# A change to a kernel

A Trainium2 kernel in raw Bass. Each change is traced through the code before it is run; then its result is given, and at the end why.

## The inputs

From the reference program:

~~~python
D_MODEL = 1024
BATCH = 1
SEQ = 512
DEPTH = 1
GRID_W = 64
CTX_LEN = 256
RMS_EPS = 1e-6
D_MIX = 2 * D_MODEL
HEAD_DIM = 64
SSD_WIDTH = D_MIX // 2
SSD_HEADS = SSD_WIDTH // HEAD_DIM
SSD_GROUPS = 4
SSD_HPG = SSD_HEADS // SSD_GROUPS
SSD_STATE = 128
SSD_CONV = 5
SSD_CHUNK = 128
SSD_CONV_DIM = SSD_WIDTH + 2 * SSD_GROUPS * SSD_STATE
HY_WIDTH = D_MIX - SSD_WIDTH
HY_HEADS = HY_WIDTH // HEAD_DIM
HY_ORDER = 2
HY_SHORT = 3
HY_EMB = 33
HY_BANDS = (HY_EMB - 1) // 2
HY_HIDDEN = 64
HY_TARGET = 1e-2
HY_FAST_DECAY = 0.3
HY_SLOW_DECAY = 1.5
HY_MAX_DECAY = math.log(HY_TARGET) / HY_FAST_DECAY
HY_MIN_DECAY = math.log(HY_TARGET) / HY_SLOW_DECAY
PEER_HEADS = 8
PEER_KEYS = 128
PEER_EXPERTS = PEER_KEYS * PEER_KEYS
PEER_TOPK = 16
PEER_DKEY = 256
PEER_BLOCK = 128
OFF_XBC = SSD_WIDTH
OFF_DT = OFF_XBC + SSD_CONV_DIM
OFF_HY = OFF_DT + 2 * SSD_HEADS
D_IN_PROJ = OFF_HY + (HY_ORDER + 1) * HY_WIDTH
DEPTH_2 = 2
N_EVEN = (DEPTH_2 + 1) // 2
N_ODD = DEPTH_2 // 2
def setup_inputs(seed=0):
    out = dict(first_inputs(seed))
    for name, value in second_inputs(seed + 1).items():
        if name != "x":
            out[name + "_2"] = value
    return out
def setup_inputs(seed=0):
    import zlib
    import numpy as np
    out = dict(_drawn_inputs(seed))
    spreads = {}
    factors = {'ssd_d': 2.803}
    for name, (base, spread) in spreads.items():
        noise = np.random.default_rng([zlib.crc32(name.encode()), seed]).standard_normal(out[name].shape)
        drawn = base * np.exp(spread * noise) if base else spread * noise
        out[name] = jnp.asarray(drawn.astype(out[name].dtype))
    for name, factor in factors.items():
        out[name] = (out[name] * factor).astype(out[name].dtype)
    return out
~~~

## The kernel

This version passes the check below. Parts that the changes do not touch are left out, as marked.

~~~python
import concourse.bass as bass
from concourse import mybir
from contextlib import ExitStack
import numpy as np
F32 = mybir.dt.float32
F32R = mybir.dt.float32r
U32 = mybir.dt.uint32
ALU = mybir.AluOpType
ACT = mybir.ActivationFunctionType
AX = mybir.AxisListType
class Queues:
    def __init__(self, nc, ctx):
        self.nc, self.ctx = nc, ctx
        self.q = {e: [] for e in ("tensor", "vector", "scalar", "gpsimd", "sync")}
        self.sems, self.count = {}, {}
        self.seen = {e: {} for e in self.q}
        self.pend = {e: {} for e in self.q}
        for e in ("tensor", "vector", "scalar", "gpsimd"):
            self.sem(e)
    def sem(self, name):
        if name not in self.sems:
            self.sems[name] = self.ctx.enter_context(self.nc.semaphore("s_" + name))
            self.count[name] = 0
        return self.sems[name]
# ... lines 25 to 40 left out
    def op(self, eng, fn, deps, inc=True):
        self._waits(eng, deps)
        if not inc:
            self.q[eng].append(("o", fn, None, 0))
            return None
        self.count[eng] += 1
        self.q[eng].append(("o", fn, self.sems[eng], 1))
        return (eng, self.count[eng])
    def V(self, fn, *deps):
        return self.op("vector", fn, deps)
    def A(self, fn, *deps):
        return self.op("scalar", fn, deps)
    def G(self, fn, *deps):
        return self.op("gpsimd", fn, deps)
    def P(self, fn, *deps, inc=True):
        return self.op("tensor", fn, deps, inc)
    def D(self, out, in_, name, *deps, eng="sync"):
        self.sem(name)
        self._waits(eng, deps)
        self.count[name] += 16
        self.q[eng].append(("o", lambda e: e.dma_start(out, in_), self.sems[name], 16))
        return (name, self.count[name])
    def barrier(self, *engines):
        for e in engines or ("tensor", "vector", "scalar", "gpsimd"):
            for s in ("tensor", "vector", "scalar", "gpsimd"):
                if self.count[s]:
                    self.pend[e][s] = self.count[s]
    def emit(self):
        block = self.ctx.enter_context(self.nc.Block())
        def run(e, items):
            for it in items:
                if it[0] == "w":
                    e.wait_ge(it[1], it[2])
                elif it[2] is None:
                    it[1](e)
                else:
                    it[1](e).then_inc(it[2], it[3])
# ... lines 78 to 82 left out
RS, RW = 3, 3
RAW = ("w_mod",)
PRM_COLS = [
# ... lines 86 to 92 left out
CST_COLS = [("ident", 128), ("ones", 128), ("bd64", 128), ("triF", 128), ("triB", 128), ("mask2", 512),
            ("lev", 768), ("reset", 512), ("iota128", 128), ("iota16", 16), ("one1", 1)]
def layout(cols):
    at, out = 0, {}
    for name, n in cols:
        out[name] = (at, n)
        at += n
    return out, at
PRM, NPRM = layout(PRM_COLS)
CST, NCST = layout(CST_COLS)
def stream_order(stages):
    out = []
    if "first" in stages:
        out += [("w_mod", 0, 48), ("w_in", 0, 48), ("w_out", 0, 16)]
    if "peer" in stages:
        out += [("wq", 0, 16)]
        for g in range(17):
            out += [("pu", 8 * g, 8)] * (g < 16) + [("pv", 8 * g - 8, 8)] * (g > 0)
    if "even" in stages:
        out += [("f1i0", 0, 44), ("f1o0", 0, 22), ("ev", 0, 24), ("evo", 0, 8), ("f2i0", 0, 44), ("f2o0", 0, 22)]
    if "odd" in stages:
        out += [("f1i1", 0, 44), ("f1o1", 0, 22), ("od", 0, 25), ("odo", 0, 8), ("f2i1", 0, 44), ("f2o1", 0, 22)]
    return out
class Program:
    def __init__(self, nc, T, stages, dumps=None):
        self.nc, self.T, self.stages, self.dumps = nc, T, stages, dumps
        self.ctx = ExitStack()
    def al(self, n):
        at = self.top
        self.top += (n + 7) // 8 * 8
        assert self.top <= self.size, (self.top, self.size)
        return at
    def v(self, at, n):
        return self.A[:, at:at + n]
    def window(self, at, n):
        if (at, n) not in self.windows:
            self.windows[at, n] = self.nc.alloc_sbuf_tensor_at(f"R{at}_{n}", [128, n], F32R, offset=self.at0 + 4 * at)
        self.live = [w for w in self.live if w[0] + w[1] <= at or w[0] >= at + n] + [(at, n)]
        return self.windows[at, n][:, :]
    def vr(self, at, n):
        a, m = next(w for w in self.live if w[0] <= at and at + n <= w[0] + w[1])
        return self.windows[a, m][:, at - a:at - a + n]
    def prm(self, name, k=0, n=1):
        return self.v(self.prm0 + PRM[name][0] + k, n)
    def cst(self, name, k=0, n=None):
        at, m = CST[name]
        return self.v(self.cst0 + at + k, m if n is None else n)
    def bank(self):
        b = self.nb
        self.nb = (self.nb + 1) % 8
        assert not self.busy[b], "bank in use"
        self.busy[b] = True
        return b
    def done(self, b, *toks):
        self.busy[b] = False
        self.free[b] = list(toks)
    def load_unit(self, u):
        if u < len(self.units):
            name, i = self.units[u]
            s = u % RS
            self.loaded[u] = self.Q.D(self.v(self.st0 + 1024 * s, 1024), self.T[name][i], f"st{s}", self.st_free.get(u - RS))
    def split_units(self, upto):
        while self.next_split <= upto and self.next_split in self.loaded:
            u = self.next_split
            self.next_split += 1
            if self.units[u][0] in RAW:
                continue
            st, wr = self.st0 + 1024 * (u % RS), self.wr0 + 2048 * (u % RW)
            t = self.split(self.v(st, 1024), wr, wr + 1024, 1024, self.loaded[u], self.wr_free.get(u - RW))
            self.splitted[u] = t
            self.st_free[u] = t
            self.load_unit(u + RS)
    def split(self, src, hi, lo, n, *deps, hi_eng="scalar", lo_eng="vector"):
        h, l = self.window(hi, n), self.window(lo, n)
        hv = h.bitcast(F32)
        t = self.act(h, src, ACT.Copy, deps) if hi_eng == "scalar" else self.cp(h, src, deps, eng=hi_eng)
        return self.tt(l, src, hv, ALU.subtract, t, eng=lo_eng)
    def released(self, u, tok):
        self.wr_free[u] = tok
        if self.units[u][0] in RAW:
            self.st_free[u] = tok
            self.load_unit(u + RS)
        self.split_units(u + RW)
    def mm(self, out, lhsT, rhs, start, stop, *deps, inc=None):
        return self.Q.P(lambda e: e.matmul(out, lhsT, rhs, start=start, stop=stop), *deps,
                        inc=stop if inc is None else inc)
    def group(self, outs, rhss, K, *deps):
        tok = None
        for k in range(K):
            u, j = divmod(self.cur, 8)
            self.cur += 1
            at = self.wr0 + 2048 * (u % RW) + 128 * j
            hi, lo = self.vr(at, 128), self.vr(at + 1024, 128)
            for i, (o, r) in enumerate(zip(outs, rhss)):
                xh, xl = r(k)
                self.mm(o, hi, xh, k == 0, False, self.splitted[u], deps, inc=False)
                self.mm(o, hi, xl, False, False, inc=False)
                tok = self.mm(o, lo, xh, False, k == K - 1, inc=i == len(outs) - 1 and (k == K - 1 or j == 7))
            if j == 7:
                self.released(u, tok)
        return tok
    def pair(self, at, nt, w=512):
        return lambda k: (self.vr(at + w * k, w), self.vr(at + w * (nt + k), w))
    def tt(self, out, a, b, op, *deps, eng="vector"):
        return self.Q.op(eng, lambda e: e.tensor_tensor(out, a, b, op), deps)
    def ts(self, out, a, s1, op0, s2=None, op1=None, *deps, eng="vector"):
        if op1 is None:
            return self.Q.op(eng, lambda e: e.tensor_scalar(out, a, s1, None, op0), deps)
        return self.Q.op(eng, lambda e: e.tensor_scalar(out, a, s1, s2, op0, op1), deps)
    def stt(self, out, a, s, b, op0, op1, *deps, eng="vector"):
        return self.Q.op(eng, lambda e: e.scalar_tensor_tensor(out=out, in0=a, scalar=s, in1=b, op0=op0, op1=op1), deps)
    def cp(self, out, a, *deps, eng="vector"):
        return self.Q.op(eng, lambda e: e.tensor_copy(out, a), deps)
    def act(self, out, a, f, *deps, bias=0.0, scale=1.0):
        return self.Q.A(lambda e: e.activation(out, a, f, bias=bias, scale=scale), *deps)
    def rec(self, out, a, *deps):
        return self.Q.V(lambda e: e.reciprocal(out, a), *deps)
    def ms(self, out, value, *deps, eng="vector"):
        return self.Q.op(eng, lambda e: e.memset(out, value), deps)
    def tr(self, out, a, *deps, inc=True):
        return self.Q.P(lambda e: e.transpose(out, a, self.cst("ident")), *deps, inc=inc)
    def dump(self, name, ap, *deps):
        if self.dumps is not None:
            self.Q.barrier("gpsimd")
            o = self.nc.dram_tensor("dump_" + name, tuple(ap.shape), F32, kind="ExternalOutput").ap()
            t = self.Q.D(o, ap, "dump", deps, eng="gpsimd")
            for e in ("vector", "scalar", "tensor", "sync"):
                self.Q.pend[e]["dump"] = t[1]
            self.outtok = t
            self.dumps.append("dump_" + name)
    def begin(self):
        nc, ctx = self.nc, self.ctx
        self.Q = Queues(nc, ctx)
# ... lines 226 to 229 left out
        self.PS = [ctx.enter_context(nc.psum_tensor(f"ps{i}", [128, 512], F32)) for i in range(8)]
        self.top, self.nb, self.busy, self.free = 0, 0, [False] * 8, [[] for _ in range(8)]
        self.st0 = self.al(1024 * RS)
        self.wr0 = self.al(2048 * RW)
        self.prm0 = self.al(NPRM)
        self.cst0 = self.al(NCST)
        self.units = [(n, i + j) for n, i, m in stream_order(self.stages) for j in range(m)]
        self.loaded, self.cur, self.next_split = {}, 0, 0
        self.st_free, self.wr_free, self.splitted = {}, {}, {}
        self.tp = self.Q.D(self.v(self.prm0, NPRM), self.T["prm"], "prm", eng="scalar")
        self.tc = self.Q.D(self.v(self.cst0, NCST), self.T["cst"], "cst", eng="scalar")
        for u in range(RS):
            self.load_unit(u)
        self.split_units(RW - 1)
        for e in ("vector", "scalar", "tensor", "gpsimd"):
            self.Q.pend[e].update({"prm": 16, "cst": 16})
        self.MOD = self.al(96)
# ... lines 247 to 251 left out
    def H(self, k):
        return self.v(self.HX + 512 * k, 512)
    def rstd(self, b, n, scale, eps, out, *deps):
        t = self.ts(out, self.PS[b][:, 0:n], scale, ALU.mult, eps, ALU.add, deps)
        self.done(b, t)
        t = self.act(out, out, ACT.Sqrt, t)
        return self.rec(out, out, t)
    def sumsq(self, srcs, n, sq, lhs, deps):
        b = self.bank()
        used = [None, None]
        for k, s in enumerate(srcs):
            q = self.v(sq + 512 * (k % 2), n)
            t = self.act(q, s, ACT.Square, used[k % 2], deps[k] if isinstance(deps, list) and len(deps) == len(srcs) else deps)
            used[k % 2] = self.mm(self.PS[b][:, 0:n], lhs, q, k == 0, k == len(srcs) - 1, t, self.free[b], inc=True)
        return b, used[(len(srcs) - 1) % 2]
    def norm(self, srcs, dsts, n, gains, shifts, eps, wk, deps, mean=False, parts=None):
        ones = self.cst("ones")
        nt = len(srcs)
        if mean:
            b = self.bank()
            for k in range(nt):
                t = self.mm(self.PS[b][:, 0:n], ones, srcs[k], k == 0, k == nt - 1, deps[k], self.free[b])
            nd = [self.stt(dsts[k], self.PS[b][:, 0:n], -1.0 / (128 * nt), srcs[k], ALU.mult, ALU.add, t) for k in range(nt)]
            self.done(b, nd[-1])
            srcs, deps = dsts, nd
        b, t = self.sumsq(srcs, n, wk, ones, deps)
        r = self.v(wk + 1024, n)
        t = self.rstd(b, n, 1.0 / (128 * nt), eps, r, t)
        out = []
        for k in range(nt):
            u = self.stt(dsts[k], srcs[k], gains[k], r, ALU.mult, ALU.mult, t)
            if shifts is not None:
                u = self.act(dsts[k], dsts[k], ACT.Identity, u, bias=shifts[k])
            if parts is not None:
                u = [u, self.split(dsts[k], parts + n * k, parts + n * (nt + k), n, u,
                                   lo_eng="gpsimd" if k % 2 else "vector")]
            out.append(u)
        return out
# ... lines 290 to 303 left out
    def modulation(self):
# ... lines 305 to 308 left out
        ROW = self.al(6144)
# ... lines 310 to 333 left out
    def col(self, i, k):
        return self.v(self.COL + 8 * i + k, 1)
    def mod(self, m, k):
        return self.v(self.MOD + 8 * m + k, 1)
    def first(self):
        Q, PS, T = self.Q, self.PS, self.T
# ... lines 340 to 342 left out
        CHX = self.al(4096)
        mark = self.top
        CHB, CHC = self.al(3072), self.al(2048)
        XTOK, BTOK, XDF, HS = self.al(6144), self.al(3072), self.al(4096), self.al(8192)
        XN = HS
        WKB = self.al(2048)
        WK = self.HX
        DT, AA, AC, DTE, ET, DW, S1, S2, S3 = (self.al(192) for _ in range(9))
        WDT = self.al(256)
        XNC = WKB
# ... lines 353 to 364 left out
        xnd = self.nc.dram_tensor("normed", (128, 4096), F32, kind="Internal").ap()
# ... lines 366 to 369 left out
        def xnc(k):
            return self.vr(WKB + 256 * k, 256), self.vr(XDF + 2048 + 256 * k, 256)
        def xnt(k, tt):
            return self.v(CHX + 512 * k + 128 * tt, 128) if tt < 4 else self.v(BTOK + 256 * k + 128 * (tt - 4), 128)
        b = self.bank()
        for tt in range(6):
            for k in range(8):
                t = self.mm(PS[b][:, 32 * tt:32 * tt + 32], xnt(k, tt), self.v(WDT + 32 * k, 32), k == 0, k == 7, tw, self.free[b])
        d3 = self.v(DT, 192).rearrange("p (c h) -> p c h", c=6)
        def row6(ap):
            return ap.unsqueeze(1).to_broadcast([128, 6, 32])
        t = self.tt(d3, PS[b][:, 0:192].rearrange("p (c h) -> p c h", c=6), row6(self.prm("dt_bias", 0, 32)), ALU.add, t)
        self.done(b, t)
        t = self.softplus(self.v(DT, 192), self.v(S1, 192), self.v(S2, 192), self.v(S3, 192), t)
        ta = self.act(self.v(S1, 32), self.prm("a_log", 0, 32), ACT.Exp, t)
        ta = self.ts(self.v(S1, 32), self.v(S1, 32), -1.0, ALU.mult, None, None, ta)
# ... lines 386 to 400 left out
        PB = WK
        AB = PB + 2 * 776
        z = [self.ms(self.v(PB + 776 * i + a, m), 0.0) for i in range(2) for a, m in ((0, 2), (514, 4), (774, 2))]
        wpb, wab, wxt = [z, z], [None, None], []
        XCT = XDF
# ... lines 406 to 441 left out
        self.dump("btok", self.v(BTOK, 3072))
        def st(d, c):
            return HS + 4096 * d + 1024 * c
        hold = None
        XW = WK
        wxw = [None, None]
        n = 0
        for d, order in ((0, (4, 5, 0, 1, 2)), (1, (5, 4, 3, 2, 1))):
# ... lines 450 to 477 left out
        def x16(at, w):
            return self.v(at, 1024).rearrange("p (h q) -> p h q", h=16)
# ... lines 480 to 487 left out
        EA, DM, CBM = WK, WK + 2048, WKB
        XD = (XDF, XTOK)
        TRI = ("triF", "triB")
# ... lines 491 to 541 left out
        XN = self.al(8192)
        self.xn = self.pair(XN, 8)
        XR = self.al(4096)
        tx = Q.D(self.v(XR, 4096), xnd, "xnr", txs, eng="scalar")
        tn = [self.split(self.v(XR + 512 * k, 512), XN + 512 * k, XN + 4096 + 512 * k, 512, tx) for k in range(8)]
        ZW, SQ, R = WK, WK + 1024, WK + 2048
        wz, wr = [None] * 2, [None, None]
# ... lines 549 to 571 left out
    def to_tok(self, o, dl, dc, t, XTOK, BTOK):
        dst, w, at = (XTOK, 1024, 128 * o) if o < 8 else (BTOK, 512, 128 * (o - 8))
# ... lines 574 to 583 left out
        self.lasttok = (t1, t2)
    def shortconv(self, o, dst, wk, wst, deps=()):
        i = self.sc
        self.sc = (self.sc + 1) % 2
        b = self.bank()
        tok = self.group([self.PS[b][:, :]], [self.xn], 8, self.free[b])
# ... lines 590 to 595 left out
        wst[i] = t
        return t
    def sine(self, x, k, f, *deps):
        t = self.ts(x, x, f, ALU.mult, None, None, deps)
        t = self.ts(k, x, float(1 / (2 * np.pi)), ALU.mult, 12582912.0, ALU.add, t)
        t = self.ts(k, k, 12582912.0, ALU.subtract, None, None, t)
        for part in (6.28125, 0.0019350051879882812, 3.0199159819567e-07):
            t = self.stt(x, k, -part, x, ALU.mult, ALU.add, t)
        t = self.ts(x, x, 3.1415925, ALU.min, -3.1415925, ALU.max, t)
        return self.act(x, x, ACT.Sin, t)
    def hyena(self, OS, low):
        Q, PS, T = self.Q, self.PS, self.T
        VC = self.al(4096)
        UT = self.al(4096)
        WK = self.al(1028)
        XP = self.al(2048)
        self.sc = 0
        z = [self.ms(self.v(WK + 514 * i + a, 1), 0.0) for i in range(2) for a in (0, 513)]
        wst = [z, z]
        xd = self.nc.dram_tensor("factors", (16, 128, 512), F32, kind="Internal").ap()
# ... lines 616 to 635 left out
        HF = self.al(4096)
        YF = self.al(4096)
        assert self.top <= keep
        self.top = keep
        TB = self.al(8192)
        KW = self.al(2048)
# ... lines 642 to 660 left out
        for order in range(2):
# ... lines 662 to 733 left out
        SQ, R = HF, HF + 1024
        self.Q.barrier()
        self.Q.barrier("sync")
        wr = [None, None]
# ... lines 738 to 744 left out
        src = [OS + 512 * k for k in range(8)] + [VC + 512 * k for k in range(8)]
# ... lines 746 to 748 left out
        OP = self.al(16384)
        to = [self.split(self.v(src[k], 512), OP + 512 * k, OP + 8192 + 512 * k, 512, lo_eng="gpsimd" if k % 2 else "vector") for k in range(16)]
        for o in range(8):
            b = self.bank()
            tok = self.group([PS[b][:, :]], [self.pair(OP, 16)], 16, to, self.free[b])
            t = self.stt(self.H(o), PS[b][:, :], self.mod(2, o), self.H(o), ALU.mult, ALU.add, tok, tx)
            self.done(b, t)
# ... lines 756 to 758 left out
    def totok4(self, SRC, DST, o, t):
        b = self.bank()
        for c in range(4):
            t1 = self.tr(self.PS[b][:, 128 * c:128 * c + 128], self.v(SRC + 512 * o + 128 * c, 128), t, self.free[b])
        d3 = self.v(DST, 4096).rearrange("p (c x) -> p c x", c=4)
        self.ut = self.cp(d3[:, :, 128 * o:128 * o + 128], self.PS[b][:, :].rearrange("p (c x) -> p c x", c=4), t1)
        self.done(b, self.ut)
        return self.ut
    def peer(self):
        Q, PS, T = self.Q, self.PS, self.T
        HN = self.HR
        self.top = HN + 8192
        dense = self.top
        ET = self.al(1536)
        mark = self.top
        QT, SK, SC, S2, CA, CB = self.al(8192), self.al(256), self.al(2048), self.al(2048), self.al(2048), self.al(2048)
        V16, I16, IF, SV, CI, CJ, EG, M8 = (self.al(256) for _ in range(8))
        WK = SC
        ts = Q.D(self.v(SK, 256), T["subk"], "subk", eng="scalar")
        nt = self.norm([self.H(k) for k in range(8)], [self.v(CA + 512 * k, 512) for k in range(8)], 512,
                       [self.col(2, k) for k in range(8)], [self.mod(3, k) for k in range(8)], 1e-6, WK, [None] * 8, parts=HN)
        hn = self.pair(HN, 8)
        tq = []
        for o in range(16):
            b = self.bank()
            tok = self.group([PS[b][:, :]], [hn], 8, nt, self.free[b])
            t = self.act(self.v(QT + 512 * o, 512), PS[b][:, :], ACT.Copy, tok)
            self.done(b, t)
            tq.append(t)
        Q.barrier("vector")
        i16u, ciu = self.v(I16, 256).bitcast(U32), self.v(CI, 128).bitcast(U32)
        cju = self.v(CJ, 256).bitcast(U32)
        io = self.cst("iota16").unsqueeze(1).unsqueeze(1).to_broadcast([128, 8, 16, 16])
        tsc = teg = None
        NEG = -3.0e38
        for tt in range(4):
            ss = []
            for q in range(4):
                b = self.bank()
                for r in range(4):
                    o = 4 * q + r
                    tm = self.mm(PS[b][:, 128 * r:128 * r + 128], self.v(QT + 512 * o + 128 * tt, 128),
                                 self.v(SK + 128 * (o % 2), 128), True, True, ts, tq, self.free[b])
                t = self.act(self.v(SC + 512 * q, 512), PS[b][:, :], ACT.Copy, tm, tsc)
                self.done(b, t)
                ss.append(t)
            def top(n, w, src, alt, val, idx, deps):
                S = lambda a, i: self.v(a + w * i, w)
                v8 = lambda i, r: self.v(val + 16 * i + 8 * r, 8)
                x8 = lambda i, r: idx[:, 16 * i + 8 * r:16 * i + 8 * r + 8]
                t1 = [Q.V(lambda e, i=i: e.max(v8(i, 0), S(src, i)), deps) for i in range(n)]
                t2 = [Q.V(lambda e, i=i: e.match_replace(S(alt, i), v8(i, 0), S(src, i), NEG), t1[i]) for i in range(n)]
                t3 = [Q.V(lambda e, i=i: e.max_index(x8(i, 0), v8(i, 0), S(src, i)), t1[i]) for i in range(n)]
                t4 = [Q.V(lambda e, i=i: e.max(v8(i, 1), S(alt, i)), t2[i]) for i in range(n)]
                t5 = [Q.V(lambda e, i=i: e.max_index(x8(i, 1), v8(i, 1), S(alt, i)), t4[i]) for i in range(n)]
                return t5[-1]
            t = top(16, 128, SC, S2, V16, i16u, ss)
            tsc = t
            t = self.cp(self.v(IF, 256), i16u, t)
            v4 = self.v(V16, 256).rearrange("p (h s k) -> p h s k", h=8, s=2)
            ca = self.v(CA, 2048).rearrange("p (h a b) -> p h a b", h=8, a=16)
            cb = self.v(CB, 2048).rearrange("p (h a b) -> p h a b", h=8, a=16)
            t = self.tt(ca, v4[:, :, 0, :].unsqueeze(3).to_broadcast([128, 8, 16, 16]),
                        v4[:, :, 1, :].unsqueeze(2).to_broadcast([128, 8, 16, 16]), ALU.add, t)
            t = top(8, 256, CA, CB, SV, ciu, t)
            u1 = self.ts(cju[:, 0:128], ciu, 4, ALU.logical_shift_right, None, None, t)
            u2 = self.ts(cju[:, 128:256], ciu, 15, ALU.bitwise_and, None, None)
            u3 = self.cp(self.v(M8, 256), cju, u1, u2)
            f4 = self.v(IF, 256).rearrange("p (h s k) -> p h s k", h=8, s=2)
            for s in range(2):
                place = self.v(M8 + 128 * s, 128).rearrange("p (h k) -> p h k", h=8).unsqueeze(3).to_broadcast([128, 8, 16, 16])
                t = self.tt(ca, place, io, ALU.is_equal, u3, te if s else None)
                t = self.tt(ca, ca, f4[:, :, s, :].unsqueeze(2).to_broadcast([128, 8, 16, 16]), ALU.mult, t)
                eg = self.v(EG + 128 * s, 128).rearrange("p (h k) -> p h k", h=8)
                te = Q.V(lambda e, eg=eg: e.tensor_reduce(eg, ca, AX.X, ALU.add), t, teg)
            g3 = self.v(SV, 128).rearrange("p (h k) -> p h k", h=8)
            mx, gg = self.v(CB, 8), self.v(CB + 128, 128).rearrange("p (h k) -> p h k", h=8)
            t = self.tt(gg, g3, g3[:, :, 0:1].to_broadcast([128, 8, 16]), ALU.subtract, te)
            t = self.act(gg, gg, ACT.Exp, t)
            t = Q.V(lambda e: e.tensor_reduce(mx, gg, AX.X, ALU.add), t)
            t = self.rec(mx, mx, t)
            t = self.tt(gg, gg, mx.unsqueeze(2).to_broadcast([128, 8, 16]), ALU.mult, t)
            b = self.bank()
            for s in range(3):
                src = self.v(EG + 128 * s, 128) if s < 2 else self.v(CB + 128, 128)
                tm = self.tr(PS[b][:, 128 * s:128 * s + 128], src, t, te, self.free[b])
            teg = tm
            t = self.act(self.v(ET, 1536).rearrange("p (s t) -> p s t", s=3)[:, :, 128 * tt:128 * tt + 128],
                         PS[b][:, 0:384].rearrange("p (s t) -> p s t", s=3), ACT.Copy, tm)
            self.done(b, t)
            tsc = [tsc, tm]
        tet = t
        Q.barrier()
        Q.barrier("sync")
        self.dump("et", self.v(ET, 1536))
        self.top = mark
        STG, AB = self.al(16384), self.al(4096)
        gd = self.nc.dram_tensor("gates", (8, 128, 8192), F32, kind="Internal").ap()
        io = self.cst("iota128")
        wab, wst, tgw = [None] * 16, [None, None], []
        for t0 in range(0, 512, 4):
            tg = t0 // 64
            stg = self.v(STG + 8192 * (tg % 2), 8192).rearrange("p (j t) -> p t j", j=128)
            b = self.bank()
            for q in range(4):
                t = t0 + q
                i = t % 16
                a1, b1 = self.v(AB + 256 * i, 128), self.v(AB + 256 * i + 128, 128)
                x1 = self.ts(a1, io, self.v(ET + t, 1), ALU.is_equal, self.v(ET + 1024 + t, 1), ALU.mult, wab[i])
                x2 = self.ts(b1, io, self.v(ET + 512 + t, 1), ALU.is_equal, None, None)
                wab[i] = self.mm(PS[b][:, 128 * q:128 * q + 128], a1, b1, True, True, x1, x2, self.free[b])
            o = t0 % 64
            t = self.act(stg[:, o:o + 4, :], PS[b][:, :].rearrange("p (t j) -> p t j", t=4), ACT.Copy, wab[i], wst[tg % 2])
            self.done(b, t)
            if t0 % 64 == 60:
                t = Q.D(gd[tg], self.v(STG + 8192 * (tg % 2), 8192), f"gw{tg % 2}", t)
                wst[tg % 2] = t
                tgw.append(t)
        self.top = dense
        OUT, TM, GB, AC = self.al(4096), self.al(1024), self.al(6144), self.al(16384)
        Q.barrier("sync", "scalar", "vector", "tensor")
        gv = gd.rearrange("g i x -> i g x")
        wg, rg = {}, {}
        def load_g(n):
            if n < 32:
                wg[n] = Q.D(self.v(GB + 2048 * (n % 3), 2048).rearrange("p (g x) -> p g x", g=8), gv[:, :, 256 * n:256 * n + 256],
                            f"gr{n % 3}", tgw, rg.get(n - 3))
        for n in range(3):
            load_g(n)
        ta, wv, wtm = {}, [None, None], [None, None]
        for g in range(17):
            if g < 16:
                ta[g] = []
                for j in range(8):
                    n, jj = 2 * g + j // 4, j % 4
                    if jj == 2 and n:
                        load_g(n + 2)
                    gb = self.v(GB + 2048 * (n % 3), 2048).rearrange("p (g j t) -> p g j t", g=8, j=4)
                    b = self.bank()
                    tok = self.group([PS[b][:, :]], [hn], 8, self.free[b])
                    ac = self.v(TM + 512 * (j % 2), 512)
                    t = self.act(ac, PS[b][:, :], ACT.Gelu, tok, wtm[j % 2], tgw if g == 0 else None)
                    self.done(b, t)
                    a3 = ac.rearrange("p (g t) -> p g t", g=8)
                    t = rg[n] = self.tt(a3, a3, gb[:, :, jj, :], ALU.mult, t, wg[n])
                    at = AC + 8192 * (g % 2) + 512 * j
                    wtm[j % 2] = self.split(ac, at, at + 4096, 512, t, wv[g % 2], tgw if g == 0 else None,
                                            lo_eng="gpsimd")
                    ta[g].append(wtm[j % 2])
            if g:
                p = g - 1
                for m in range(8):
                    b = self.bank()
                    tok = self.group([PS[b][:, :]], [self.pair(AC + 8192 * (p % 2), 8)], 8, ta[p], self.free[b])
                    o = self.v(OUT + 512 * m, 512)
                    if p == 0:
                        t = self.cp(o, PS[b][:, :], tok)
                    else:
                        t = self.tt(o, o, PS[b][:, :], ALU.add, tok, to[m])
                    if p == 0 and m == 0:
                        to = [None] * 8
                    to[m] = t
                    self.done(b, t)
                wv[p % 2] = tok
        self.dump("pe", self.v(OUT, 4096))
        tr = [self.stt(self.H(k), self.v(OUT + 512 * k, 512), self.mod(5, k), self.H(k), ALU.mult, ALU.add, to[k]) for k in range(8)]
        self.norm([self.H(k) for k in range(8)], [self.H(k) for k in range(8)], 512,
                  [self.prm("final_norm", k) for k in range(8)], None, 1e-6, AC, tr, parts=self.HR)
        Q.barrier()
        self.dump("x1", self.v(self.HX, 4096))
        self.top = self.base
    ALPHA = 4.0 ** 0.25
    def ln(self, i, wk, deps, parts):
        return self.norm([self.H(k) for k in range(8)], [self.H(k) for k in range(8)], 512,
                         [self.prm("ln_g", 8 * i + k) for k in range(8)], [self.prm("ln_b", 8 * i + k) for k in range(8)],
                         1e-5 / self.ALPHA ** 2, wk, deps, mean=True, parts=parts)
    def split_tiles(self, src, at, nt, *deps):
        return [self.split(self.v(src + 512 * k, 512), at + 512 * k, at + 512 * (nt + k), 512, deps,
                           lo_eng="gpsimd" if k % 2 else "vector") for k in range(nt)]
    def add_back(self, src, K, factor, *deps):
        out = []
        for o in range(8):
            b = self.bank()
            tok = self.group([self.PS[b][:, :]], [src], K, deps, self.free[b])
            t = self.stt(self.H(o), self.PS[b][:, :], factor / self.ALPHA, self.H(o), ALU.mult, ALU.add, tok)
            self.done(b, t)
            out.append(t)
        return out
    def ffn(self, i, parts):
        PS = self.PS
        self.top = self.HR + 8192
        HB = self.al(22 * 1024)
        WK = self.al(1536)
        TM = self.al(1024)
        hr = self.pair(self.HR, 8)
        th = []
        wtm = [None, None]
# ... lines 956 to 969 left out
        self.top = self.base
    def conv4(self, dst, wk, wst, w, nw, o, bias, *deps):
        i = self.sc
        self.sc = (self.sc + 1) % 2
        b = self.bank()
        tok = self.group([self.PS[b][:, :]], [self.pair(self.HR, 8)], 8, self.free[b])
# ... lines 976 to 981 left out
        wst[i] = t
        return t
    def even(self):
        Q, PS, T = self.Q, self.PS, self.T
        hr = self.pair(self.HR, 8)
        self.top = self.HR + 8192
        YM = self.al(4096)
        WK, PW, SM = self.al(1536), self.al(1030), self.al(64)
        RGW, WIF = self.al(1024), self.al(64)
# ... lines 991 to 993 left out
        U, R, I_, GX = self.al(2048), self.al(2048), self.al(2048), self.al(2048)
        self.sc = 0
        z = [self.ms(self.v(PW + 515 * i, 3), 0.0) for i in range(2)]
        wst = [z, z]
# ... lines 998 to 1002 left out
        tg = []
# ... lines 1004 to 1008 left out
        tg = t
# ... lines 1010 to 1018 left out
        TH = self.v(YM + 2048, 2048)
# ... lines 1020 to 1035 left out
        DW = self.al(2048)
        BC = SM + 16
# ... lines 1038 to 1041 left out
        G = lambda i: self.A[0:4, G4 + 512 * i:G4 + 512 * i + 512]
# ... lines 1043 to 1067 left out
        VC = DW
# ... lines 1069 to 1087 left out
        for h in range(4):
# ... lines 1089 to 1098 left out
            for j in range(4):
                N = 512 - 128 * j
# ... lines 1101 to 1134 left out
    def head_norm(self, tiles, mat, n, eps, gain, shift, wk, r2, deps, after=None):
        wr = [after, after]
# ... lines 1137 to 1149 left out
        self.hn_tok = t
    def shifted(self, o, dst, wk, wst, mu):
        i = self.sc
        self.sc = (self.sc + 1) % 2
        b = self.bank()
        tok = self.group([self.PS[b][:, :]], [self.pair(self.HODD, 8)], 8, self.free[b])
        p = wk + 513 * i
        t = self.act(self.v(p + 1, 512), self.PS[b][:, :], ACT.Copy, tok, wst[i])
        self.done(b, t)
        t = self.tt(dst, self.v(p, 512), self.v(p + 1, 512), ALU.subtract, t)
        t = self.stt(dst, dst, mu, self.v(p + 1, 512), ALU.mult, ALU.add, t)
        wst[i] = t
        return t
    def tok4(self, src, dst, nt, o, deps, eng="vector"):
        b = self.bank()
        for c in range(4):
            t = self.tr(self.PS[b][:, 128 * c:128 * c + 128], self.v(src + 128 * c, 128), deps, self.free[b], inc=c == 3)
        d = self.v(dst, 512 * nt).rearrange("p (c x) -> p c x", c=4)[:, :, 128 * o:128 * o + 128]
        s = self.PS[b][:, :].rearrange("p (c x) -> p c x", c=4)
        t = self.cp(d, s, t) if eng == "vector" else self.act(d, s, ACT.Copy, t)
        self.done(b, t)
        return t
    def odd(self):
        Q, PS, T = self.Q, self.PS, self.T
        YM = self.al(4096)
        WK, PW, PC = self.al(1536), self.al(1026), self.al(32)
        LR, LW_ = self.al(512), self.al(512)
        tw = Q.D(self.v(LW_, 512), T["lora"], "lora", eng="sync")
        top0 = self.top
        R, K, KK = self.al(2048), self.al(2048), self.al(2048)
        AR, AT, BT, KT, VT = self.al(4096), self.al(2048), self.al(2048), self.al(2048), self.al(2048)
        mark = self.top
        V, LW, AV, CU = self.al(2048), self.al(2048), self.al(2048), self.al(2048)
# ... lines 1183 to 1185 left out
        wst = [z, z]
        assert AT == self.HODD
        hxd = self.nc.dram_tensor("waiting", (128, 4096), F32, kind="Internal").ap()
# ... lines 1189 to 1211 left out
        wr = [None, None]
# ... lines 1213 to 1259 left out
        WT, HH = self.HX, self.HX + 2048
# ... lines 1261 to 1264 left out
        def head(h, sl):
            buf = bufs[sl]
            MQ, NQ, XT, X, Z, L, AU = (buf + a for a in (0, 1024, 2048, 2560, 3072, 3584, 4096))
# ... lines 1268 to 1365 left out
        S = bufs[0]
# ... lines 1367 to 1403 left out
        HR = self.al(8192)
# ... lines 1405 to 1407 left out
        GQ, GK, BC, VC, SO = self.al(1024), self.al(1024), self.al(1024), self.al(2048), self.al(2048)
        KE, VT, KT, AT, KV, S = self.al(1024), self.al(2048), self.al(1024), self.al(2048), self.al(2048), self.al(2048)
        E1, E2, GB, WG, GD, DC = self.al(1024), self.al(1024), self.al(256), self.al(128), self.al(512), self.al(16)
# ... lines 1411 to 1414 left out
        for at, n, f in proj:
# ... lines 1416 to 1450 left out
        te = self.tt(self.v(KE, 1024), self.v(GK, 1024), e1, ALU.mult, t4, tp[GK])
# ... lines 1452 to 1509 left out
def build(nc, T, stages, dumps=None):
    p = Program(nc, T, stages, dumps)
    with p.ctx:
# ... lines 1513 to 1538 left out
        t = p.Q.D(T["out"].rearrange("(k p) t -> p k t", p=128), p.v(p.HX, 4096).rearrange("p (k t) -> p k t", k=8), "out")
        p.Q._waits("sync", [t])
        p.Q.emit()
def blocks(w):
    K, N = w.shape
    a = w.reshape(K // 128, 128, N // 128, 128).transpose(2, 0, 1, 3)
    return units(a.reshape(-1, 128, 128))
def units(a):
    return np.ascontiguousarray(a.reshape(-1, 8, 128, 128).transpose(0, 2, 1, 3)).reshape(-1, 128, 1024)
def cols(x):
    x = np.asarray(x)
    return x.reshape(-1, 128).T
# ... lines 1551 to 1570 left out
        dft.append(np.concatenate([x.reshape(4, 128, 512).transpose(1, 0, 2).reshape(128, 2048) for x in parts], 1))
# ... lines 1572 to 1579 left out
def lay_out(I):
    I = {k: np.asarray(v) for k, v in I.items()}
# ... lines 1582 to 1584 left out
    P = {
# ... lines 1586 to 1639 left out
def kernel(**inputs):
    import concourse.bacc as _bacc
    from concourse.bass_utils import run_bass_kernel_spmd as _run
    arrays = lay_out(inputs)
    nc = _bacc.Bacc("TRN2", target_bir_lowering=False, num_devices=1)
    T = {n: nc.dram_tensor(f"in_{n}", a.shape, F32, kind="ExternalInput").ap() for n, a in arrays.items()}
    T["out"] = nc.dram_tensor("out_0_dram", (1024, 512), F32, kind="ExternalOutput").ap()
    build(nc, T, ("first", "peer", "even", "odd"))
    r = _run(nc, [{f"in_{n}": a for n, a in arrays.items()}], core_ids=[0])
    return np.ascontiguousarray(r.results[0]["out_0_dram"].T)[None]
~~~

## The check

Each version is built for the chip and then run in the instruction-level simulator with its race detector on. The run must end, and the outputs must be finite and agree with the reference within bounds. A version can fail by a data race, a semaphore race, a deadlock, NaN or inf, wrong values, a read of memory that it has not written, or a refusal by the build. The simulator fills memory that was never written with NaN and refuses most reads of bytes that still belong to an earlier tile.

## Change 1, to the kernel above

~~~diff
--- before.py
+++ after.py
@@ -106,8 +106,12 @@
         out += [("w_mod", 0, 48), ("w_in", 0, 48), ("w_out", 0, 16)]
     if "peer" in stages:
         out += [("wq", 0, 16)]
-        for g in range(17):
-            out += [("pu", 8 * g, 8)] * (g < 16) + [("pv", 8 * g - 8, 8)] * (g > 0)
+        NB, order = Program.NB, Program.expert_order()
+        out += [("pu", 0, 8 * NB)]
+        for s in range(17):
+            for j in range(8):
+                out += [("pu", 8 * order[s] + j, 1)] if s < 16 and order[s] >= NB else []
+                out += [("pv", 8 * order[s - 1] + j, 1)] if s else []
     if "even" in stages:
         out += [("f1i0", 0, 44), ("f1o0", 0, 22), ("ev", 0, 24), ("evo", 0, 8), ("f2i0", 0, 44), ("f2o0", 0, 22)]
     if "odd" in stages:
@@ -158,7 +162,7 @@
             if self.units[u][0] in RAW:
                 continue
             st, wr = self.st0 + 1024 * (u % RS), self.wr0 + 2048 * (u % RW)
-            t = self.split(self.v(st, 1024), wr, wr + 1024, 1024, self.loaded[u], self.wr_free.get(u - RW))
+            t = self.split(self.v(st, 1024), wr, wr + 1024, 1024, self.loaded[u], self.wr_free.get(u - RW), lo_eng=self.w_lo)
             self.splitted[u] = t
             self.st_free[u] = t
             self.load_unit(u + RS)
@@ -234,7 +238,7 @@
         self.prm0 = self.al(NPRM)
         self.cst0 = self.al(NCST)
         self.units = [(n, i + j) for n, i, m in stream_order(self.stages) for j in range(m)]
-        self.loaded, self.cur, self.next_split = {}, 0, 0
+        self.loaded, self.cur, self.next_split, self.w_lo = {}, 0, 0, "vector"
         self.st_free, self.wr_free, self.splitted = {}, {}, {}
         self.tp = self.Q.D(self.v(self.prm0, NPRM), self.T["prm"], "prm", eng="scalar")
         self.tc = self.Q.D(self.v(self.cst0, NCST), self.T["cst"], "cst", eng="scalar")
@@ -764,16 +768,20 @@
         self.ut = self.cp(d3[:, :, 128 * o:128 * o + 128], self.PS[b][:, :].rearrange("p (c x) -> p c x", c=4), t1)
         self.done(b, self.ut)
         return self.ut
+    NB, UT = 10, 10
+    @classmethod
+    def expert_order(cls):
+        return [cls.NB] + list(range(cls.NB)) + list(range(cls.NB + 1, 16))
     def peer(self):
         Q, PS, T = self.Q, self.PS, self.T
         HN = self.HR
         self.top = HN + 8192
         dense = self.top
-        ET = self.al(1536)
+        ET, SP = self.al(1536), self.al(2048)
         mark = self.top
-        QT, SK, SC, S2, CA, CB = self.al(8192), self.al(256), self.al(2048), self.al(2048), self.al(2048), self.al(2048)
-        V16, I16, IF, SV, CI, CJ, EG, M8 = (self.al(256) for _ in range(8))
-        WK = SC
+        QT, SK, SC0, S2, CA, CB = self.al(8192), self.al(256), self.al(4096), self.al(2048), self.al(2048), self.al(2048)
+        V16, I16, IF, SV, CI, CJ, EG, M8, GG = (self.al(256) for _ in range(9))
+        WK = SC0
         ts = Q.D(self.v(SK, 256), T["subk"], "subk", eng="scalar")
         nt = self.norm([self.H(k) for k in range(8)], [self.v(CA + 512 * k, 512) for k in range(8)], 512,
                        [self.col(2, k) for k in range(8)], [self.mod(3, k) for k in range(8)], 1e-6, WK, [None] * 8, parts=HN)
@@ -789,19 +797,39 @@
         i16u, ciu = self.v(I16, 256).bitcast(U32), self.v(CI, 128).bitcast(U32)
         cju = self.v(CJ, 256).bitcast(U32)
         io = self.cst("iota16").unsqueeze(1).unsqueeze(1).to_broadcast([128, 8, 16, 16])
-        tsc = teg = None
+        tsc, teg = [None, None], None
         NEG = -3.0e38
-        for tt in range(4):
+        acts = self.nc.dram_tensor("acts", (8 * self.NB, 128, 512), F32, kind="Internal").ap()
+        spill, early = [], [0]
+        def u_tiles(n):
+            for _ in range(n):
+                c = early[0]
+                if c == 8 * self.NB:
+                    return
+                early[0] += 1
+                b = self.bank()
+                tok = self.group([PS[b][:, :]], [hn], 8, self.free[b])
+                at = self.v(SP + 512 * (c % 4), 512)
+                t = self.act(at, PS[b][:, :], ACT.Gelu, tok, spill[c - 4] if c >= 4 else None)
+                self.done(b, t)
+                spill.append(Q.D(acts[c], at, f"sp{c % 4}", t))
+        self.w_lo = "gpsimd"
+        def scores(tt):
             ss = []
+            SC = SC0 + 2048 * (tt % 2)
             for q in range(4):
                 b = self.bank()
                 for r in range(4):
                     o = 4 * q + r
                     tm = self.mm(PS[b][:, 128 * r:128 * r + 128], self.v(QT + 512 * o + 128 * tt, 128),
                                  self.v(SK + 128 * (o % 2), 128), True, True, ts, tq, self.free[b])
-                t = self.act(self.v(SC + 512 * q, 512), PS[b][:, :], ACT.Copy, tm, tsc)
+                t = self.act(self.v(SC + 512 * q, 512), PS[b][:, :], ACT.Copy, tm, tsc[tt % 2])
                 self.done(b, t)
                 ss.append(t)
+            return ss
+        ssn = scores(0)
+        for tt in range(4):
+            ss, SC = ssn, SC0 + 2048 * (tt % 2)
             def top(n, w, src, alt, val, idx, deps):
                 S = lambda a, i: self.v(a + w * i, w)
                 v8 = lambda i, r: self.v(val + 16 * i + 8 * r, 8)
@@ -813,7 +841,10 @@
                 t5 = [Q.V(lambda e, i=i: e.max_index(x8(i, 1), v8(i, 1), S(alt, i)), t4[i]) for i in range(n)]
                 return t5[-1]
             t = top(16, 128, SC, S2, V16, i16u, ss)
-            tsc = t
+            tsc[tt % 2] = t
+            if tt < 3:
+                ssn = scores(tt + 1)
+            u_tiles(self.UT)
             t = self.cp(self.v(IF, 256), i16u, t)
             v4 = self.v(V16, 256).rearrange("p (h s k) -> p h s k", h=8, s=2)
             ca = self.v(CA, 2048).rearrange("p (h a b) -> p h a b", h=8, a=16)
@@ -832,7 +863,7 @@
                 eg = self.v(EG + 128 * s, 128).rearrange("p (h k) -> p h k", h=8)
                 te = Q.V(lambda e, eg=eg: e.tensor_reduce(eg, ca, AX.X, ALU.add), t, teg)
             g3 = self.v(SV, 128).rearrange("p (h k) -> p h k", h=8)
-            mx, gg = self.v(CB, 8), self.v(CB + 128, 128).rearrange("p (h k) -> p h k", h=8)
+            mx, gg = self.v(GG, 8), self.v(GG + 128, 128).rearrange("p (h k) -> p h k", h=8)
             t = self.tt(gg, g3, g3[:, :, 0:1].to_broadcast([128, 8, 16]), ALU.subtract, te)
             t = self.act(gg, gg, ACT.Exp, t)
             t = Q.V(lambda e: e.tensor_reduce(mx, gg, AX.X, ALU.add), t)
@@ -840,16 +871,13 @@
             t = self.tt(gg, gg, mx.unsqueeze(2).to_broadcast([128, 8, 16]), ALU.mult, t)
             b = self.bank()
             for s in range(3):
-                src = self.v(EG + 128 * s, 128) if s < 2 else self.v(CB + 128, 128)
+                src = self.v(EG + 128 * s, 128) if s < 2 else self.v(GG + 128, 128)
                 tm = self.tr(PS[b][:, 128 * s:128 * s + 128], src, t, te, self.free[b])
             teg = tm
             t = self.act(self.v(ET, 1536).rearrange("p (s t) -> p s t", s=3)[:, :, 128 * tt:128 * tt + 128],
                          PS[b][:, 0:384].rearrange("p (s t) -> p s t", s=3), ACT.Copy, tm)
             self.done(b, t)
-            tsc = [tsc, tm]
-        tet = t
-        Q.barrier()
-        Q.barrier("sync")
+        tet = [t, tm, te]
         self.dump("et", self.v(ET, 1536))
         self.top = mark
         STG, AB = self.al(16384), self.al(4096)
@@ -864,62 +892,73 @@
                 t = t0 + q
                 i = t % 16
                 a1, b1 = self.v(AB + 256 * i, 128), self.v(AB + 256 * i + 128, 128)
-                x1 = self.ts(a1, io, self.v(ET + t, 1), ALU.is_equal, self.v(ET + 1024 + t, 1), ALU.mult, wab[i])
+                x1 = self.ts(a1, io, self.v(ET + t, 1), ALU.is_equal, self.v(ET + 1024 + t, 1), ALU.mult, wab[i], tet)
                 x2 = self.ts(b1, io, self.v(ET + 512 + t, 1), ALU.is_equal, None, None)
                 wab[i] = self.mm(PS[b][:, 128 * q:128 * q + 128], a1, b1, True, True, x1, x2, self.free[b])
             o = t0 % 64
-            t = self.act(stg[:, o:o + 4, :], PS[b][:, :].rearrange("p (t j) -> p t j", t=4), ACT.Copy, wab[i], wst[tg % 2])
+            t = self.act(stg[:, o:o + 4, :], PS[b][:, :].rearrange("p (t j) -> p t j", t=4), ACT.Copy, wab[i], wst[tg % 2], tet)
             self.done(b, t)
+            if t0 // 4 % 3 == 2:
+                u_tiles(1)
             if t0 % 64 == 60:
                 t = Q.D(gd[tg], self.v(STG + 8192 * (tg % 2), 8192), f"gw{tg % 2}", t)
                 wst[tg % 2] = t
                 tgw.append(t)
         self.top = dense
-        OUT, TM, GB, AC = self.al(4096), self.al(1024), self.al(6144), self.al(16384)
-        Q.barrier("sync", "scalar", "vector", "tensor")
+        OUT, TM, GB, AC = self.al(4096), self.al(1536), self.al(6144), self.al(16384)
+        Q.barrier("scalar", "vector", "gpsimd")
         gv = gd.rearrange("g i x -> i g x")
         wg, rg = {}, {}
+        order = self.expert_order()
+        u_tiles(8 * self.NB)
+        self.w_lo = "vector"
         def load_g(n):
             if n < 32:
-                wg[n] = Q.D(self.v(GB + 2048 * (n % 3), 2048).rearrange("p (g x) -> p g x", g=8), gv[:, :, 256 * n:256 * n + 256],
+                at = 2 * order[n // 2] + n % 2
+                wg[n] = Q.D(self.v(GB + 2048 * (n % 3), 2048).rearrange("p (g x) -> p g x", g=8), gv[:, :, 256 * at:256 * at + 256],
                             f"gr{n % 3}", tgw, rg.get(n - 3))
+        wtm, la = {}, {}
+        def load_a(c):
+            if c < 128 and order[c // 8] < self.NB:
+                la[c] = Q.D(self.v(TM + 512 * (c % 3), 512), acts[8 * order[c // 8] + c % 8], f"la{c % 3}", wtm.get(c - 3), spill)
         for n in range(3):
             load_g(n)
-        ta, wv, wtm = {}, [None, None], [None, None]
-        for g in range(17):
-            if g < 16:
-                ta[g] = []
-                for j in range(8):
-                    n, jj = 2 * g + j // 4, j % 4
+        ta, wv = {}, [None, None]
+        to = [None] * 8
+        for s in range(17):
+            for j in range(8):
+                c = 8 * s + j
+                if s < 16:
+                    g = order[s]
+                    n, jj = 2 * s + j // 4, j % 4
                     if jj == 2 and n:
                         load_g(n + 2)
+                    load_a(c + 2)
                     gb = self.v(GB + 2048 * (n % 3), 2048).rearrange("p (g j t) -> p g j t", g=8, j=4)
-                    b = self.bank()
-                    tok = self.group([PS[b][:, :]], [hn], 8, self.free[b])
-                    ac = self.v(TM + 512 * (j % 2), 512)
-                    t = self.act(ac, PS[b][:, :], ACT.Gelu, tok, wtm[j % 2], tgw if g == 0 else None)
-                    self.done(b, t)
+                    ac = self.v(TM + 512 * (c % 3), 512)
+                    if g < self.NB:
+                        t = la[c]
+                    else:
+                        b = self.bank()
+                        tok = self.group([PS[b][:, :]], [hn], 8, self.free[b])
+                        t = self.act(ac, PS[b][:, :], ACT.Gelu, tok, wtm.get(c - 3), tgw if s == 0 else None)
+                        self.done(b, t)
                     a3 = ac.rearrange("p (g t) -> p g t", g=8)
                     t = rg[n] = self.tt(a3, a3, gb[:, :, jj, :], ALU.mult, t, wg[n])
-                    at = AC + 8192 * (g % 2) + 512 * j
-                    wtm[j % 2] = self.split(ac, at, at + 4096, 512, t, wv[g % 2], tgw if g == 0 else None,
-                                            lo_eng="gpsimd")
-                    ta[g].append(wtm[j % 2])
-            if g:
-                p = g - 1
-                for m in range(8):
+                    at = AC + 8192 * (s % 2) + 512 * j
+                    wtm[c] = self.split(ac, at, at + 4096, 512, t, wv[s % 2], tgw if s == 0 else None, lo_eng="gpsimd")
+                    ta.setdefault(s, []).append(wtm[c])
+                if s:
                     b = self.bank()
-                    tok = self.group([PS[b][:, :]], [self.pair(AC + 8192 * (p % 2), 8)], 8, ta[p], self.free[b])
-                    o = self.v(OUT + 512 * m, 512)
-                    if p == 0:
-                        t = self.cp(o, PS[b][:, :], tok)
+                    tok = self.group([PS[b][:, :]], [self.pair(AC + 8192 * ((s - 1) % 2), 8)], 8, ta[s - 1], self.free[b])
+                    o = self.v(OUT + 512 * j, 512)
+                    if s == 1:
+                        t = self.cp(o, PS[b][:, :], tok, spill)
                     else:
-                        t = self.tt(o, o, PS[b][:, :], ALU.add, tok, to[m])
-                    if p == 0 and m == 0:
-                        to = [None] * 8
-                    to[m] = t
+                        t = self.tt(o, o, PS[b][:, :], ALU.add, tok, to[j])
+                    to[j] = t
                     self.done(b, t)
-                wv[p % 2] = tok
+                    wv[(s - 1) % 2] = tok
         self.dump("pe", self.v(OUT, 4096))
         tr = [self.stt(self.H(k), self.v(OUT + 512 * k, 512), self.mod(5, k), self.H(k), ALU.mult, ALU.add, to[k]) for k in range(8)]
         self.norm([self.H(k) for k in range(8)], [self.H(k) for k in range(8)], 512,
~~~

### Trace

1. Hunks in order.
- `stream_order`: 80 `pu` units, then per slot s and per j an optional `pu` and a `pv`, by `order`.
- `split_units`, `begin`: `w_lo` picks the engine of the weights' low part.
- `peer` layout: `SP` 2048 words, `SC0` 4096, `GG` 256, class constants `NB, UT = 10, 10`.
- `u_tiles`: PSUM bank, `SP` slot c%4, semaphores `sp0..3`, DRAM `acts` (80,128,512). `w_lo` becomes gpsimd.
- `scores`: SC doubled, `tsc` a two-entry list, one tile computed ahead.
- `mx`, `gg` move from CB to GG. Two barriers go; `tet` replaces them.
- Gate loop: extra `tet` waits and `u_tiles(1)`.
- Dense phase: TM three slots, the barrier now names scalar, vector, gpsimd; `load_a` with `la0..2`; p-loop folded into the j-loop.

2. Does unit consumption match the stream? Each K=8 group consumes one unit. `wq` takes 16. `u_tiles(10)` four times gives 40. In the gate loop `t0 // 4` runs 0..127 and equals 2 mod 3 for 2,5,..,125, which is 42 calls, of which 40 act before `c == 8 * self.NB` returns. Total 80, and the later `u_tiles(8 * self.NB)` does nothing. Slot s=0: `order[0]`=10, units pu 80..87. s=1: pv 80..87 only. s=11: pu 88+j alternates with pv 8*9+j, and the code issues the `hn` group before the `pair` group for each j. s=16: pv 120..127. The order matches.

3. Can a deadlock arise from the new order? Every `deps` value is a token already created when the item is appended (`spill[c - 4]`, `wtm.get(c - 3)`, `rg.get(n - 3)`), and every queue holds items in creation order. Waits therefore point only backwards, with no cycle.

4. Weights with `lo_eng="gpsimd"`: operands are SBUF, which GpSimd may use. The act waits `loaded` and `wr_free`; the gpsimd subtract waits the act; `st_free[u]` and `splitted[u]` are the gpsimd token, whose completion implies both parts. Switching back to vector keeps the same tokens. Closed.

5. SC halves. scores(0) writes SC0..+2048, where `norm` used `WK = SC0` for squares and r. The writing act waits `tm`, which waits `tq`, whose groups waited `nt` from all eight stt and splits. scores(1) writes the upper half with `tsc[1]` None; no phase-local earlier user exists there, since norm uses only 1536 words and its destinations are CA..CB, contiguous 4096 words. scores(2) waits `tsc[0]`, the last `max_index` of tile 0. A count on vector's semaphore needs every earlier vector increment, so `match_replace` and `max` reads of SC have finished too. scores(3) uses `tsc[1]` likewise.

6. The old `tsc = [tsc, tm]` protected CB+128, read by the transpose, against the next tile's `top` on CB. With `gg` in GG, is GG itself protected? Tile tt+1 writes GG after `te`, whose reduce waits `teg` (the earlier transposes) on the same vector queue, so the later subtract cannot issue before that wait. EG is guarded by the same `teg`. CB now has only vector users. Closed.

7. Do inner functions disturb outer names? `scores` and `u_tiles` assign their own `t`, `tm`, `b`, `tok`; the outer `t` from `top` survives to `self.cp(self.v(IF, 256), i16u, t)`. `early` is a list, so mutation works. `tq` and `ts` stay bound.

8. SP ring: act c waits `spill[c-4]` and the DMA waits the act, so each `sp` semaphore has one DMA in flight. The Trainium skill's DMA page warns that two DMAs in flight on one semaphore can satisfy a wait early; here that cannot happen. `la[c]` waits `wtm[c-3]`, which follows the consumption of `la[c-3]`, so the same holds.

9. Removed barriers before the gates. Relative to `mark`: QT 0-8192, SK to 8448, SC0 to 12544, S2 to 14592, CA to 16640, CB to 18688, V16 through M8 to 20736, GG to 20992. STG is 0-16384, AB 16384-20480.
- Vector writes AB over CA's tail, CB, V16..EG. x1 waits `tet = [t, tm, te]`; `tm` covers the tensor reads of EG and waited the last `gg` multiply, hence all vector reads of SV and others. x2 follows x1 on its queue.
- Scalar writes STG0 over QT (tensor reads precede `tm`) and STG1 over SK (tensor reads precede `tm`), SC0, S2, CA (vector users precede `te`). It waits `tet`.
- ET is read as pointer scalars; `t` is the last ET act, and its count covers all four.

10. Dense overlaps, relative to `dense`: ET 0-1536, SP to 3584, STG0 to 11776, STG1 to 19968, AB to 24064. New: OUT 0-4096, TM to 5632, GB to 11776, AC to 28160.
- GB lies on STG0; sync's `load_g` waits `tgw`, all eight store tokens, which themselves waited the scalar writes. The missing sync barrier is covered.
- TM lies on STG0; the s=0 acts wait `tgw`. The first `load_a` that acts is c+2=8, slot 2, with `wtm[5]`.
- AC slot 0 lies exactly on STG1 and waits `tgw` at s=0; slot 1 lies on AB, read by tensor, and the scalar barrier carries tensor's count. The gpsimd low half waits its act.
- OUT lies on ET and SP and 512 words of STG0. `self.cp(o, PS[b][:, :], tok, spill)` waits the spills; vector's barrier covers ET; `tok` follows `tgw` through `ta[0]`.
- Tensor lost its barrier, but its PSUM writes wait `self.free[b]` and its AC reads wait `ta`.

11. Loads against use. `la[8]` is issued at c=6, `la[87]` at c=85; c=88 computes directly after `wtm[85]`. `acts` reads wait all 80 spills, so the DRAM write precedes the read. `load_g(3)` comes at n=1, jj=2, waits `rg[0]`, slot 0. Column offset is 256*(2*order[n//2]+n%2), four j of 64 tokens each, matching block g. wg[31] is loaded at n=29.

12. AC rotation: s=2 writes slot 0 waiting `wv[0]`, which after s=1, j=7 is that last group's token. At s=16 slot 1 is read while nothing is written. The final `norm` uses AC slot 0, whose last reads were at s=15, ordered before `to`. `to` is now defined before the loop.

13. Banks: every `bank()` is followed by `done` before another is taken, `u_tiles` included, since the gate loop calls it after `self.done(b, t)`.

14. Space: the three layouts above `dense` end at 24576, 24064 and 28160 words; the peak was 27648, so the growth is 512 words, 2 KiB per partition. NPRM, HX/HR placement and `self.size` are in left-out lines, so the total cannot be formed; some risk remains. New semaphores number seven, small growth.

15. The left-out `_waits` and the rest of `begin` hide list flattening and pending counts, but nested lists were already passed there. The riskiest new access is OUT over SP and STG0 at s=1, closed by `tok, spill`; next is STG/AB over the routing buffers, closed by `tet`. No fault was found, and the remaining doubt is space. The forecast is a pass.

Verdict before the run: it passes the check (chance of passing: 83 in 100).

### Result

The version passed the check.

## Why change 1 passed

A near version failed with a data race:

~~~text
RaceCondition: Single-core race (core 0)
WRITE(A_49) without proper synchronization with prior op READ(A_49) which is PE instruction #3726, but this WRITE is only synchronized with PE instructions through #3723.
Prior Instruction I-4353 :  PE Matmult out=[dt.float32@ps3_set+256:[[512, 128], [1, 128]]] in=[dt.float32@A_49_set+9832:[[53100, 128], [1, 128]], dt.float32@A_49_set+45216:[[53100, 128], [1, 128]]] start_tensor_calc=True stop_tensor_calc=True is_transpose=True tile_size=(128, 128) tile_position=(0, 0)  update:S[s_tensor]++1
[cut]
~~~

From that version to this one:

~~~diff
--- before.py
+++ after.py
@@ -781,5 +781,5 @@
         mark = self.top
         QT, SK, SC0, S2, CA, CB = self.al(8192), self.al(256), self.al(4096), self.al(2048), self.al(2048), self.al(2048)
-        V16, I16, IF, SV, CI, CJ, EG, M8 = (self.al(256) for _ in range(8))
+        V16, I16, IF, SV, CI, CJ, EG, M8, GG = (self.al(256) for _ in range(9))
         WK = SC0
         ts = Q.D(self.v(SK, 256), T["subk"], "subk", eng="scalar")
@@ -864,5 +864,5 @@
                 te = Q.V(lambda e, eg=eg: e.tensor_reduce(eg, ca, AX.X, ALU.add), t, teg)
             g3 = self.v(SV, 128).rearrange("p (h k) -> p h k", h=8)
-            mx, gg = self.v(CB, 8), self.v(CB + 128, 128).rearrange("p (h k) -> p h k", h=8)
+            mx, gg = self.v(GG, 8), self.v(GG + 128, 128).rearrange("p (h k) -> p h k", h=8)
             t = self.tt(gg, g3, g3[:, :, 0:1].to_broadcast([128, 8, 16]), ALU.subtract, te)
             t = self.act(gg, gg, ACT.Exp, t)
@@ -872,5 +872,5 @@
             b = self.bank()
             for s in range(3):
-                src = self.v(EG + 128 * s, 128) if s < 2 else self.v(CB + 128, 128)
+                src = self.v(EG + 128 * s, 128) if s < 2 else self.v(GG + 128, 128)
                 tm = self.tr(PS[b][:, 128 * s:128 * s + 128], src, t, te, self.free[b])
             teg = tm
~~~

The place most exposed is the scratch that holds the normalised gates. Each tile's third transpose reads it on the tensor engine while vector moves on to the next tile. Before the change, `tsc = [tsc, tm]` made the next score copies wait for the transposes, and the next `top` waited for those copies. The change keeps only `tsc[tt % 2] = t` and computes scores ahead, so that path is gone.

The near version still kept the gates at `CB + 128`. Its message names a `PE Matmult` with `is_transpose=True` and output `ps3_set+256`. Column 256 is s=2, the transpose of `self.v(CB + 128, 128)`. The unsynchronised write is not named. It is likely the next tile's `match_replace` into `S(alt, 0)`, which covers CB to CB+255 and comes before the `te` reduce that waits `teg`. Its waits reach only #3723, not #3726.

In the passing version `gg` and `mx` lie in `GG`. Their next writes follow `te`, and `te = Q.V(..., t, teg)` waits for all three transposes of the previous tile. CB then has only vector users in the tile loop. The deciding rule comes from the code and the message: a write must wait for an earlier read on another engine, here through a semaphore.

On a chip. No chip run of this version is shown, and a pass in the simulator leaves that open.

The trace in hindsight. The forecast was right. Step 6 decided it: it names what `tsc = [tsc, tm]` protected and shows `teg` reaching the GG writes through `te`. Recounted: 42 gate-loop calls with 40 acting, routing layout ending 20992 words above `mark`, peak 27648 to 28160 words, seven new semaphores. Its CB remark holds for the tile loop. Step 14 left the space total open because `self.size` and other lines are not printed; the pass settles that the build accepts it. Step 15's reliance on the left-out `_waits` is likewise met in the simulator.

To carry over. When a change drops a token from a wait list to let work run ahead, list every buffer that the token protected by way of later instructions, and check that each one's next write still waits for the other engine's last read.
